# Per-tile normalisation interleaved with the residual update, and a new order of the weight-split steps on VectorE at the block boundaries

A Trainium2 kernel in raw Bass, reviewed for correctness before it was run.

## The reference

~~~python
import math
import jax, jax.numpy as jnp
from jax import lax
import numpy as np
D_MODEL = 1024
BATCH = 1
SEQ = 256
DEPTH = 2
D_SSD = D_MODEL
SSD_HEAD_DIM = 64
SSD_HEADS = D_SSD // SSD_HEAD_DIM
SSD_GROUPS = 4
SSD_HPG = SSD_HEADS // SSD_GROUPS
SSD_STATE = 128
CONV_K = 4
SSD_CHUNK = 128
CONV_CH = D_SSD + 2 * SSD_GROUPS * SSD_STATE
D_GMLP = D_MODEL
GMLP_CHUNK = 128
GMLP_HEADS = 8
GMLP_HEAD_DIM = D_GMLP // GMLP_HEADS
D_MIX = D_SSD + D_GMLP
D_IN = 2 * D_SSD + 2 * SSD_GROUPS * SSD_STATE + SSD_HEADS + 2 * D_GMLP
D_FF = 2816
N_EXPERTS = 8
TOP_K = 2
NORM_EPS = 1e-6
kernel_name = "hybrid_ssd_gmlp_moe_adaln_block"
def rms_norm(x, eps=NORM_EPS):
    x32 = x.astype(jnp.float32)
    y = x32 * lax.rsqrt(jnp.mean(x32 * x32, axis=-1, keepdims=True) + eps)
    return y.astype(x.dtype)
def causal_dwconv(u, w, bias):
    ch = u.shape[-1]
    out = lax.conv_general_dilated(
        u, w[:, None, :].astype(u.dtype), window_strides=(1,), padding=[(CONV_K - 1, 0)],
        dimension_numbers=("NWC", "WIO", "NWC"), feature_group_count=ch)
    return out + bias
def ssd_mixer(z, xs, bm, cm, dt_raw, conv_w, conv_b, dt_bias, a_log, d_skip, norm_w):
    b, l, _ = xs.shape
    nc = l // SSD_CHUNK
    xbc = jax.nn.silu(causal_dwconv(jnp.concatenate([xs, bm, cm], axis=-1), conv_w, conv_b))
    xs, bm, cm = jnp.split(xbc, [D_SSD, D_SSD + SSD_GROUPS * SSD_STATE], axis=-1)
    xh = xs.reshape(b, nc, SSD_CHUNK, SSD_GROUPS, SSD_HPG, SSD_HEAD_DIM)
    bc = bm.reshape(b, nc, SSD_CHUNK, SSD_GROUPS, SSD_STATE).astype(jnp.float32)
    cc = cm.reshape(b, nc, SSD_CHUNK, SSD_GROUPS, SSD_STATE).astype(jnp.float32)
    dt = jax.nn.softplus((dt_raw + dt_bias).astype(jnp.float32))
    dt = dt.reshape(b, nc, SSD_CHUNK, SSD_GROUPS, SSD_HPG)
    a = -jnp.exp(a_log.astype(jnp.float32)).reshape(SSD_GROUPS, SSD_HPG)
    a_cs = jnp.cumsum(dt * a, axis=2)
    xdt = xh.astype(jnp.float32) * dt[..., None]
    causal = jnp.tril(jnp.ones((SSD_CHUNK, SSD_CHUNK), dtype=bool))
    seg = a_cs[:, :, :, None] - a_cs[:, :, None]
    decay = jnp.exp(jnp.where(causal[None, None, :, :, None, None], seg, -jnp.inf))
    cb = jnp.einsum("bcqgn,bcsgn->bcqsg", cc, bc)
    y_diag = jnp.einsum("bcqsg,bcqsge,bcsgep->bcqgep", cb, decay, xdt)
    decay_states = jnp.exp(a_cs[:, :, -1:] - a_cs)
    states = jnp.einsum("bcsgn,bcsge,bcsgep->bcgepn", bc, decay_states, xdt)
    chunk_decay = jnp.exp(a_cs[:, :, -1])
    def step(h, inp):
        s_c, d_c = inp
        return d_c[..., None, None] * h + s_c, h
    h0 = jnp.zeros((b, SSD_GROUPS, SSD_HPG, SSD_HEAD_DIM, SSD_STATE), jnp.float32)
    _, prev = lax.scan(step, h0, (jnp.moveaxis(states, 1, 0), jnp.moveaxis(chunk_decay, 1, 0)))
    prev = jnp.moveaxis(prev, 0, 1)
    y_off = jnp.einsum("bcqgn,bcgepn,bcqge->bcqgep", cc, prev, jnp.exp(a_cs))
    y = y_diag + y_off + xh.astype(jnp.float32) * d_skip.reshape(SSD_GROUPS, SSD_HPG)[:, :, None]
    y = y.reshape(b, l, D_SSD).astype(z.dtype)
    return rms_norm(y * jax.nn.silu(z)) * norm_w
def gmlp_mixer(u, v, ws, bs, v_norm_w, out_norm_w):
    b, l, _ = u.shape
    nc = l // GMLP_CHUNK
    u = jax.nn.gelu(u).reshape(b, nc, GMLP_CHUNK, GMLP_HEADS, GMLP_HEAD_DIM)
    v = jax.nn.gelu(v).reshape(b, nc, GMLP_CHUNK, GMLP_HEADS, GMLP_HEAD_DIM)
    v = rms_norm(v) * v_norm_w.reshape(GMLP_HEADS, GMLP_HEAD_DIM)
    causal = jnp.tril(jnp.ones((GMLP_CHUNK, GMLP_CHUNK), dtype=bool))
    ws_m = jnp.where(causal[None], ws, jnp.zeros_like(ws))
    sv = jnp.einsum("hts,bcshd->bcthd", ws_m, v) + bs.T[None, None, :, :, None]
    y = (u * sv).reshape(b, l, D_GMLP)
    return rms_norm(y) * out_norm_w
def swiglu(h, w_gate, w_up, w_down):
    return (jax.nn.silu(h @ w_gate) * (h @ w_up)) @ w_down
def moe_swiglu(h, router_w, router_b, w_gate, w_up, w_down):
    logits = (h @ router_w + router_b).astype(jnp.float32)
    top_vals, top_idx = lax.top_k(logits, TOP_K)
    probs = jax.nn.softmax(top_vals, axis=-1)
    gates = jnp.sum(jax.nn.one_hot(top_idx, N_EXPERTS, dtype=probs.dtype) * probs[..., None], axis=-2)
    out = jnp.zeros(h.shape, jnp.float32)
    for e in range(N_EXPERTS):
        out = out + gates[..., e:e + 1] * swiglu(h, w_gate[e], w_up[e], w_down[e])
    return out.astype(h.dtype)
def setup_inputs(seed: int = 0) -> dict:
    key = jax.random.key(seed)
    ks = iter(jax.random.split(key, 40))
    n_dense = (DEPTH + 1) // 2
    n_moe = DEPTH // 2
    def nrm(shape, scale):
        return jax.random.normal(next(ks), shape, jnp.float32) * scale
    x = nrm((BATCH, SEQ, D_MODEL), 1.0)
    c = nrm((BATCH, D_MODEL), 1.0)
    ada_w = nrm((DEPTH, D_MODEL, 6 * D_MODEL), 0.5 * D_MODEL ** -0.5)
    ada_b = nrm((DEPTH, 6 * D_MODEL), 0.02)
    w_in = nrm((DEPTH, D_MODEL, D_IN), D_MODEL ** -0.5)
    conv_w = nrm((DEPTH, CONV_K, CONV_CH), CONV_K ** -0.5)
    conv_b = nrm((DEPTH, CONV_CH), 0.02)
    dt0 = jnp.exp(jax.random.uniform(next(ks), (DEPTH, SSD_HEADS), jnp.float32,
                                     math.log(1e-3), math.log(1e-1)))
    dt_bias = dt0 + jnp.log(-jnp.expm1(-dt0))
    a_log = jnp.log(jax.random.uniform(next(ks), (DEPTH, SSD_HEADS), jnp.float32, 1.0, 16.0))
    d_skip = 1.0 + nrm((DEPTH, SSD_HEADS), 0.1)
    ssd_norm_w = 1.0 + nrm((DEPTH, D_SSD), 0.05)
    gmlp_v_norm_w = 1.0 + nrm((DEPTH, D_GMLP), 0.05)
    gmlp_ws = nrm((DEPTH, GMLP_HEADS, GMLP_CHUNK, GMLP_CHUNK), GMLP_CHUNK ** -0.5)
    gmlp_bs = nrm((DEPTH, GMLP_HEADS, GMLP_CHUNK), 0.02)
    gmlp_out_norm_w = 1.0 + nrm((DEPTH, D_GMLP), 0.05)
    w_out = nrm((DEPTH, D_MIX, D_MODEL), D_MIX ** -0.5)
    dense_w_gate = nrm((n_dense, D_MODEL, D_FF), D_MODEL ** -0.5)
    dense_w_up = nrm((n_dense, D_MODEL, D_FF), D_MODEL ** -0.5)
    dense_w_down = nrm((n_dense, D_FF, D_MODEL), D_FF ** -0.5)
    router_w = nrm((n_moe, D_MODEL, N_EXPERTS), D_MODEL ** -0.5)
    router_b = nrm((n_moe, N_EXPERTS), 0.01)
    moe_w_gate = nrm((n_moe, N_EXPERTS, D_MODEL, D_FF), D_MODEL ** -0.5)
    moe_w_up = nrm((n_moe, N_EXPERTS, D_MODEL, D_FF), D_MODEL ** -0.5)
    moe_w_down = nrm((n_moe, N_EXPERTS, D_FF, D_MODEL), D_FF ** -0.5)
    final_norm_w = 1.0 + nrm((D_MODEL,), 0.05)
    return {"x": x, "c": c, "ada_w": ada_w, "ada_b": ada_b, "w_in": w_in,
            "conv_w": conv_w, "conv_b": conv_b, "dt_bias": dt_bias, "a_log": a_log,
            "d_skip": d_skip, "ssd_norm_w": ssd_norm_w, "gmlp_v_norm_w": gmlp_v_norm_w,
            "gmlp_ws": gmlp_ws, "gmlp_bs": gmlp_bs, "gmlp_out_norm_w": gmlp_out_norm_w,
            "w_out": w_out, "dense_w_gate": dense_w_gate, "dense_w_up": dense_w_up,
            "dense_w_down": dense_w_down, "router_w": router_w, "router_b": router_b,
            "moe_w_gate": moe_w_gate, "moe_w_up": moe_w_up, "moe_w_down": moe_w_down,
            "final_norm_w": final_norm_w}
def reference(x, c, ada_w, ada_b, w_in, conv_w, conv_b, dt_bias, a_log, d_skip, ssd_norm_w,
              gmlp_v_norm_w, gmlp_ws, gmlp_bs, gmlp_out_norm_w, w_out, dense_w_gate, dense_w_up,
              dense_w_down, router_w, router_b, moe_w_gate, moe_w_up, moe_w_down, final_norm_w):
    gs = SSD_GROUPS * SSD_STATE
    splits = list(np.cumsum([D_SSD, D_SSD, gs, gs, SSD_HEADS, D_GMLP]))
    cond = jax.nn.silu(c)
    for i in range(DEPTH):
        mod = (cond @ ada_w[i] + ada_b[i])[:, None, :]
        sh1, sc1, g1, sh2, sc2, g2 = jnp.split(mod, 6, axis=-1)
        h = rms_norm(x) * (1.0 + sc1) + sh1
        proj = h @ w_in[i]
        z, xs, bm, cm, dt_raw, u, v = jnp.split(proj, splits, axis=-1)
        y_ssd = ssd_mixer(z, xs, bm, cm, dt_raw, conv_w[i], conv_b[i], dt_bias[i], a_log[i],
                          d_skip[i], ssd_norm_w[i])
        y_gmlp = gmlp_mixer(u, v, gmlp_ws[i], gmlp_bs[i], gmlp_v_norm_w[i], gmlp_out_norm_w[i])
        mix = jnp.concatenate([y_ssd, y_gmlp], axis=-1) @ w_out[i]
        x = x + (1.0 + g1) * mix
        h = rms_norm(x) * (1.0 + sc2) + sh2
        j = i // 2
        if i % 2 == 0:
            f = swiglu(h, dense_w_gate[j], dense_w_up[j], dense_w_down[j])
        else:
            f = moe_swiglu(h, router_w[j], router_b[j], moe_w_gate[j], moe_w_up[j], moe_w_down[j])
        x = x + (1.0 + g2) * f
    return rms_norm(x) * final_norm_w
_drawn_inputs = setup_inputs
def setup_inputs(seed=0):
    import zlib
    import numpy as np
    out = dict(_drawn_inputs(seed))
    spreads = {}
    factors = {'router_b': 3.662}
    for name, (base, spread) in spreads.items():
        noise = np.random.default_rng([zlib.crc32(name.encode()), seed]).standard_normal(out[name].shape)
        drawn = base * np.exp(spread * noise) if base else spread * noise
        out[name] = __import__('jax').numpy.asarray(drawn.astype(out[name].dtype))
    for name, factor in factors.items():
        out[name] = (out[name] * factor).astype(out[name].dtype)
    return out
~~~

## The kernel before

This version passed the check below.

Parts that the change does not touch are left out, as marked.

~~~python
from contextlib import ExitStack
import concourse.bass as bass
from concourse import mybir
F32 = mybir.dt.float32
F32R = mybir.dt.float32r
BF16 = mybir.dt.bfloat16
I32 = mybir.dt.int32
U32 = mybir.dt.uint32
ALU = mybir.AluOpType
ACT = mybir.ActivationFunctionType
AX_X = mybir.AxisListType.X
P = 128
D = 1024
KD = D // P
SEQ = 256
NT = SEQ // P
LAYERS = 2
HEADS = 16
HD = 64
GROUPS = 4
HPG = HEADS // GROUPS
STATE = 128
CONV_K = 4
PAD = CONV_K - 1
XBC = D + 2 * GROUPS * STATE
CX = XBC // P
GH = 8
FF = 2816
EXPERTS = 8
EPS = 1e-6
D_IN = 2 * D + 2 * GROUPS * STATE + HEADS + 2 * D
COL_Z, COL_XBC = 0, D
COL_DT = COL_XBC + XBC
COL_U = COL_DT + HEADS
COL_V = COL_U + D
UNIT = 2048
PANEL = UNIT // KD
RING = 6
LEAD = 3
AHEAD = 2
START = KD
NJ = FF // PANEL
KK = UNIT // D
SEG = 6
JOBS = 14
SMALL = 104
CONVB, SSDW, VNW, ONW = 64, 80, 88, 96
SH1, SC1, G1, SH2, SC2, G2 = range(6)
WIN = 4 * (D // PANEL) + (XBC - D) // PANEL
WOUT = 2 * D // (KK * P)
# ... lines 51 to 59 left out
def hybrid_trunk(nc, x_in, c_in, ada_w, ada_b, w_in, conv_w, conv_b, dt_bias, a_log, d_skip, ssd_norm_w,
                 gmlp_v_norm_w, gmlp_ws, gmlp_bs, gmlp_out_norm_w, w_out, dense_w_gate, dense_w_up,
                 dense_w_down, router_w, router_b, moe_w_gate, moe_w_up, moe_w_down, final_norm_w, out):
    with ExitStack() as ctx:
# ... lines 64 to 79 left out
        x, _ = place("x", [P, NT, D])
        xn, at_xn = place("xn", [P, NT, D])
        y, _ = place("y", [P, NT, D], at=at_xn)
        hTh, at_hTh = place("hTh", [P, KD, SEQ], F32R)
# ... lines 84 to 147 left out
        epsb, _ = place("epsb", [P, 1])
        ss, _ = place("ss", [P, 8])
        table_load, _ = place("table_load", [P, 1])
        vs, _ = place("vs", [P, NT * GH])
        dtt, _ = place("dtt", [P, 10, NT * HEADS])
        zeros, _ = place("zeros", [P, 512], BF16)
        B = [ctx.enter_context(nc.psum_tensor(f"bank{b}", [P, 512], F32)) for b in range(8)]
        def sem(name):
            return ctx.enter_context(nc.semaphore(name))
        landed = [sem(f"landed{s}") for s in range(RING)]
        ada_landed = [sem(f"ada_landed{s}") for s in range(2)]
        (hi_done, split_done, gemm_done, ada_used, mod_ps, mod_done, consts, c_landed, c_ps, small_landed, small_ps, small_used,
         cond_ready, x_landed, rms_done, xn_ready, xT_ps, hT_done, hTh_done, hTl_done, ws_landed, wsT_ps,
         wsT_done, dtw_landed, hv_landed, dt_ps, dt_abs, dt_exp, dA_done, acs_ps, acs_done, acs_exp, proj_evac,
         conv_done, silu_done, bs_landed, v_sq, v_sum, v_ms, v_done, sv_ps, gate_done, gsq_done, gss_ps, grms_done, u_done,
# ... lines 163 to 167 left out
         fn_landed, out_done, stored) = [sem(n) for n in (
            "hi_done split_done gemm_done ada_used mod_ps mod_done consts c_landed c_ps small_landed small_ps small_used "
            "cond_ready x_landed rms_done xn_ready xT_ps hT_done hTh_done hTl_done ws_landed wsT_ps "
            "wsT_done dtw_landed hv_landed dt_ps dt_abs dt_exp dA_done acs_ps acs_done acs_exp proj_evac "
            "conv_done silu_done bs_landed v_sq v_sum v_ms v_done sv_ps gate_done gsq_done gss_ps grms_done u_done "
# ... lines 173 to 178 left out
        def slot(n):
            return (START + n) % RING
        first_win = [0, WIN + WOUT + 3 * NJ]
        first_wout = [f + WIN for f in first_win]
        dense0 = first_wout[0] + WOUT
        moe0 = first_wout[1] + WOUT
        def splits(n):
            return 3 if dense0 <= n < dense0 + 3 * NJ or n >= moe0 else 2
        def first_of(n):
            return max(f for f in (first_win[0], dense0, first_win[1], moe0) if f <= n)
        def pair_number(n):
            return (n - first_of(n)) % splits(n)
# ... lines 191 to 218 left out
        def _(sp):
# ... lines 220 to 248 left out
            for layer in range(LAYERS):
                for i in range(AHEAD):
                    load(first_win[layer] + i, panel(w_in[layer], win_col(i)), KD)
                if layer:
                    sp.wait_ge(x_done, 2)
# ... lines 254 to 258 left out
                for i in range(WIN + LEAD):
                    if AHEAD <= i < WIN:
                        load(first_win[layer] + i, panel(w_in[layer], win_col(i)), KD)
                    for part in early_ada(layer, i - LEAD):
                        load_ada(*part)
                for i in range(WOUT + LEAD):
                    if i < WOUT:
                        load(first_wout[layer] + i, rows(w_out[layer], D * (1 - i // 4) + KK * P * (i % 4)), KK)
                    if layer == 0:
                        for part in late_ada(i - LEAD):
                            load_ada(*part)
                if layer == 0:
# ... lines 271 to 275 left out
                    def load_pair(i, seg_of):
                        for b in range(2):
# ... lines 278 to 281 left out
                            for k in range(4):
                                load_ada(*seg_of(b), 4 * (1 - b) + k)
                    load_pair(0, lambda b: ((0, G2), (1, SH1))[b])
                    with sp.Fori(1, NJ // 2) as i:
                        load_pair(i, lambda b: (1, i - 1 + b))
                    load(dense0 + 3 * NJ - 1, rows(dn, (NJ - 1) * PANEL), KK)
            sp.dma_start(rw[:], router_w[0].rearrange("(k p) e -> p k e", p=P)).then_inc(r_landed, 16)
# ... lines 289 to 326 left out
            for t in range(NT):
                sp.wait_ge(out_done, t + 1)
                sp.dma_start(out[0, t * P:(t + 1) * P, :], xn[:, t]).then_inc(stored, 16)
            sp.wait_ge(stored, 16 * NT)
        @block.gpsimd
# ... lines 332 to 380 left out
        def _(act):
# ... lines 382 to 394 left out
            def root_mean(n):
                act.activation(table_load[:], epsb[:], ACT.Sqrt)
                for t in range(NT):
                    if n:
                        act.wait_ge((x_tile, x_done)[t], n)
                    o.link(act.activation(xn[:, t], x[:, t], ACT.Square, accum_out=ss[:, t:t + 1]))
                    act.activation(ss[:, 2 + t:3 + t], ss[:, t:t + 1], ACT.Sqrt, bias=epsb[:, 0:1], scale=1.0 / D).then_inc(rms_done, 1)
            def turned_hi(n):
                for b in range(4):
# ... lines 404 to 415 left out
            for layer in range(LAYERS):
                g0 = first_win[layer]
                if layer == 0:
                    root_mean(norm)
                    hi(g0)
                    hi(g0 + 1)
                else:
                    hi(g0)
                    hi(g0 + 1)
                    root_mean(norm)
                turned_hi(2 * layer)
# ... lines 427 to 431 left out
                for i in range(WIN):
                    act.wait_ge(gemm_done, g0 + i + 1)
                    ps = B[i % 2]
                    if i < 8:
# ... lines 436 to 449 left out
                    if i < WIN - 1:
                        hi(g0 + i + 2)
                    if i == 1:
                        act.wait_ge(dt_abs, layer + 1)
# ... lines 454 to 491 left out
                for h in range(GH):
                    act.wait_ge(u_done, 4 * layer + h // 2 + 1)
                    act.activation(mgh[:, h], u[:, h], ACT.Copy, scale=pcol[:, layer, ONW + h:ONW + h + 1]).then_inc(mgh_done, 1)
                hi(first_wout[layer] + 1)
                act.wait_ge(yz_done, layer + 1)
                for t in range(NT):
                    o.step(act.activation(z[:, t], y[:, t], ACT.Square, accum_out=ss[:, 4 + t:5 + t]))
                act.wait_ge(act_order, o.n)
                act.activation(ss[:, 6:8], ss[:, 4:6], ACT.Sqrt, bias=epsb[:, 0:1], scale=1.0 / D).then_inc(yms_done, 1)
                for i in range(2, WOUT):
                    hi(first_wout[layer] + i)
                    if i == 3:
                        for k in range(KD):
# ... lines 505 to 507 left out
                    if i == 5:
                        gb_evac(2 * layer)
                after = dense0 if layer == 0 else moe0
                hi(after)
                root_mean(norm)
                hi(after + 1)
                norm += 1
                if layer == 0:
# ... lines 516 to 586 left out
        def _(pe):
# ... lines 588 to 641 left out
            def turn_x(n):
                for t in range(NT):
                    pe.wait_ge(xn_ready, NT * n + t + 1)
                    for k in range(KD):
                        ins = pe.transpose(B[4 + k // 2][:, (k % 2 * NT + t) * P:(k % 2 * NT + t + 1) * P], xn[:, t, k * P:k * P + P], ident[:])
                        if t == NT - 1 and k % 2:
                            ins.then_inc(xT_ps, 1)
# ... lines 649 to 667 left out
            for layer in range(LAYERS):
                if layer:
                    turn_x(2 * layer)
                g0 = first_win[layer]
                def segments(i):
                    pe.wait_ge(decin_done, 8 * layer + i + 1)
# ... lines 674 to 704 left out
                for i in range(WIN):
                    if i >= 2:
                        pe.wait_ge(proj_evac, WIN * layer + i - 1)
                    if i < 8 or 12 <= i < 16:
                        turned(g0 + i, B[i % 2], h_ready(8 * layer) if i == 0 else None)
                    else:
                        natural(g0 + i, 0, lambda t: B[i % 2][:, t * PANEL:(t + 1) * PANEL], hTh, hTl, NT)
                    if i == 0:
                        pe.wait_ge(dtw_landed, 16 * (layer + 1))
# ... lines 714 to 777 left out
                pe.wait_ge(y_done, 4 * (layer + 1))
                for i in range(WOUT):
                    if i < 4:
                        pe.wait_ge(mgl_done, GH * layer + KK * (i + 1))
                    sh, sl = (mgh, mgl) if i < 4 else (msh, msl)
                    deep(first_wout[layer] + i, 0, sh, sl, KK * (i % 4), NT, i == 0, i == WOUT - 1)
                    if i == 1:
                        pe.wait_ge(yn_done, layer + 1)
# ... lines 786 to 804 left out
                def gate_up(n, F, turn, xh, xl, nt, between, incoming=None, ready=None):
                    pe.wait_ge(sg_done, F)
                    natural(n, turn, lambda t: B[0][:, t * PANEL:(t + 1) * PANEL], xh, xl, nt, ready)
                    if between is not None:
                        turn_product(between, nt)
                    if incoming is not None:
                        gather(incoming)
                    pe.wait_ge(act_done, F)
                    natural(n + 1, turn, lambda t: B[1][:, t * PANEL:(t + 1) * PANEL], xh, xl, nt)
                if layer == 0:
                    gate_up(dense0, 0, 0, hTh, hTl, NT, None, None, h_ready(4))
# ... lines 816 to 844 left out
            def gather(job):
# ... lines 846 to 849 left out
                for k in range(KD):
                    for t in range(NT):
                        pe.matmul(B[6 + k // 4][:, k % 4 * P:k % 4 * P + P], xn[:, t, k * P:k * P + P], pick[:, t], start=(t == 0), stop=(t == NT - 1), skip_group_check=True)
                for t in range(NT):
                    ins = pe.transpose(B[3][:, t * P:t * P + P], pick[:, t], ident[:])
# ... lines 855 to 864 left out
            def moe_iter(n, F, turn, xb, start=False, last=False, incoming=None, ended=None):
                gate_up(n, F, turn, jobh[xb], jobl[xb], 1, F - 1, incoming)
                if ended is not None:
                    scatter(ended, 1 - xb, 0)
                pe.wait_ge(actT_done, F)
                deep(n + 2, turn, actTh, actTl, 0, 1, start, last)
                if ended is not None:
                    scatter(ended, 1 - xb, 1)
            gather(0)
            clear_acc(1)
            pe.wait_ge(table_done, 1)
            pairs = pe.value_load(table[0:1, 0:1], min_val=4, max_val=6)
            pe.wait_ge(jobl_done, 1)
            gate_up(moe0, NJ, 0, jobh[0], jobl[0], 1, None)
            with pe.Fori(0, pairs) as m:
                for b in range(2):
                    job, n0, F0, turn = 2 * m + b, moe0 + 2 + 33 * b, NJ + 22 * m + NJ * b, NJ * m
                    moe_iter(n0, F0 + 1, turn, b, start=True, ended=job - 1)
                    moe_iter(n0 + 3, F0 + 2, turn, b, incoming=job + 1)
                    n0 += 6
                    with pe.Fori(0, 4) as i:
                        for c in range(2):
                            moe_iter(n0 + 3 * c, F0 + 2 * i + c + 3, turn + i, b)
                    pe.wait_ge(jobl_done, job + 2)
                    moe_iter(n0 + 24, F0 + NJ, turn, 1 - b, last=True)
            for t in range(NT):
                scatter(2 * pairs - 1, 1, t)
        @block.vector
        def _(dve):
            o = Order(dve, dve_order)
            link, step = o.link, o.step
            def lo(n, turn=0):
                dve.wait_ge(hi_done, n + 1 + RING * turn)
                h, l = pair_of(n)
                dve.tensor_tensor(l, raw[:, slot(n)], h.bitcast(F32), ALU.subtract).then_inc(split_done, 1)
            def ada(layer, seg, k):
                a = 8 * (SEG * layer + seg - 2) + k
                half = 4 * (SEG * layer + seg - 2) + k // 2
                dve.wait_ge(ada_landed[k % 2], 16 * half + 16)
                if k == 0:
                    dve.wait_ge(mod_ps, SEG * layer + seg)
                    dve.tensor_scalar(acc[:], adaw[:, 0], cond[:, 0:1], None, ALU.mult).then_inc(ada_used, 1)
                else:
                    dve.wait_ge(ada_used, a)
                    dve.scalar_tensor_tensor(acc[:], adaw[:, k % 2], cond[:, k:k + 1], acc[:], ALU.mult, ALU.add).then_inc(ada_used, 1)
            def mod_evac(s):
                dve.wait_ge(mod_ps, s + 1)
                dve.tensor_tensor(mod[:, bass.ds(s, 1)].rearrange("p a k -> p (a k)"), B[3][:, 0:KD], abcol[:, bass.ds(s * KD, KD)], ALU.add).then_inc(mod_done, 1)
            def normalise(n):
                for t in range(NT):
                    dve.wait_ge(rms_done, NT * n + t + 1)
                    link(dve.reciprocal(ss[:, 2 + t:3 + t], ss[:, 2 + t:3 + t]))
                    dve.tensor_scalar(xn[:, t], x[:, t], ss[:, 2 + t:3 + t], None, ALU.mult).then_inc(xn_ready, 1)
            def modulate(n, layer, shift, scale, low=True):
                dve.wait_ge(mod_done, SEG * layer + scale + 1)
                link(dve.tensor_scalar(mod[:, SEG * layer + scale], mod[:, SEG * layer + scale], 1.0, None, ALU.add))
                def low_part(b):
                    dve.wait_ge(hTh_done, 4 * n + b + 1)
                    dve.tensor_tensor(hTl[:, 2 * b:2 * b + 2], hT[:, 2 * b:2 * b + 2], hTh[:, 2 * b:2 * b + 2].bitcast(F32), ALU.subtract).then_inc(hTl_done, 1)
                for b in range(4):
                    dve.wait_ge(xT_ps, 4 * n + b + 1)
                    for kk in range(2):
                        k = 2 * b + kk
                        ins = dve.tensor_scalar(hT[:, k], B[4 + b][:, kk * SEQ:kk * SEQ + SEQ], mod[:, SEG * layer + scale, k:k + 1],
                                                mod[:, SEG * layer + shift, k:k + 1], ALU.mult, ALU.add)
                    ins.then_inc(hT_done, 1)
                    if low and b:
                        low_part(b - 1)
                if low:
                    low_part(3)
            def make_diag(n, layer, seg):
                dve.wait_ge(mod_done, SEG * layer + seg + 1)
                for k in range(KD):
                    ins = dve.tensor_scalar(diag[:, k], ident[:], mod[:, SEG * layer + seg, k:k + 1], None, ALU.mult)
                ins.then_inc(diag_done, 1)
            def residual(n, source, tmp, ended=None, between=None):
                dve.wait_ge(gb_done, n + 1)
                for q in range(4):
                    t, half = divmod(q, 2)
                    if ended is not None and q == 0:
                        dve.wait_ge(tile_done, n + 1)
                    if ended is not None and q == 2:
                        dve.wait_ge(gemm_done, ended)
                    if between is not None and q == 2:
                        between()
                        dve.wait_ge(scat_done, 4 * pairs + 3)
                    if q == 3:
                        dve.wait_ge(x_tile, n + 1)
                    link(dve.scalar_tensor_tensor(tmp(q), gbc[:, half * 512:half * 512 + 512], 1.0, source(q), ALU.add, ALU.mult))
                    ins = dve.tensor_tensor(x[:, t, half * 512:half * 512 + 512], x[:, t, half * 512:half * 512 + 512], tmp(q), ALU.add)
                    if q % 2:
                        ins.then_inc((x_tile, x_done)[t], 1)
                    else:
                        step(ins)
            def scratch(q):
                return diag[:, 4 * (q % 2):4 * (q % 2) + 4].rearrange("p k n -> p (k n)")
            dve.wait_ge(consts, 1)
            dve.wait_ge(cond_ready, 1)
            for k in range(START):
                dve.wait_ge(landed[k % RING], 16 * (k // RING + 1))
                if k == 0:
                    dve.tensor_scalar(acc0[:], raw[:, 0], cond[:, 0:1], None, ALU.mult).then_inc(split_done, 1)
                else:
                    dve.wait_ge(split_done, k)
                    dve.scalar_tensor_tensor(acc0[:], raw[:, k % RING], cond[:, k:k + 1], acc0[:], ALU.mult, ALU.add).then_inc(split_done, 1)
                if k == 5:
                    normalise(0)
            dve.wait_ge(small_ps, 1)
            for layer in range(LAYERS):
                dve.tensor_copy(pcol[:, layer], B[2][:, 2 * layer * P:2 * layer * P + SMALL])
                dve.tensor_copy(abcol[:, layer * SEG * KD:(layer + 1) * SEG * KD], B[2][:, (2 * layer + 1) * P:(2 * layer + 1) * P + SEG * KD]).then_inc(small_used, 1)
            dve.wait_ge(small_used, LAYERS)
            lo(first_win[0])
            dve.wait_ge(mod_ps, 2)
            dve.tensor_tensor(mod[:, 0:2].rearrange("p a k -> p (a k)"), B[3][:, 0:2 * KD], abcol[:, 0:2 * KD], ALU.add).then_inc(mod_done, 2)
            norm = 0
            for layer in range(LAYERS):
                g0 = first_win[layer]
                if layer:
                    normalise(2 * layer)
                    lo(g0 + 1)
                modulate(2 * layer, layer, SH1, SC1)
                if layer == 0:
                    lo(g0 + 1)
                T = [dtt[:, n] for n in range(10)]
                def gather_y(i):
                    c, g = divmod(i, GROUPS)
                    yt = y[:, c, g * 256:g * 256 + 256]
                    dve.wait_ge(yd_ps, 8 * layer + (i | 1) + 1)
                    ins = dve.tensor_tensor(yt, yt, B[4 + i // 2 % 2][:, i % 2 * 256:i % 2 * 256 + 256], ALU.add)
                    if c:
                        link(ins)
                        dve.wait_ge(yo_ps, layer + 1)
                        link(dve.tensor_tensor(yoff[:].rearrange("p (e d) -> p e d", e=HPG), B[6 + g // 2][:, g % 2 * 256:g % 2 * 256 + 256].rearrange("p (e d) -> p e d", e=HPG),
                                               T[5][:, HEADS + g * HPG:HEADS + (g + 1) * HPG].unsqueeze(2).broadcast_to([P, HPG, HD]), ALU.mult))
                        ins = dve.tensor_tensor(yt, yt, yoff[:], ALU.add)
                    if i % 2:
                        ins.then_inc(y_done, 1)
                    else:
                        step(ins)
                def segment(i):
                    dve.wait_ge(seg_ps, 8 * layer + i + 1)
                    if i >= 2:
                        dve.wait_ge(yd_ps, 8 * layer + i - 1)
                    for e in range(HPG):
                        h = i // GROUPS * HEADS + i % GROUPS * HPG + e
                        ins = dve.tensor_scalar(dec[:, i % 2, e], B[2][:, e * P:e * P + P], T[4][:, h:h + 1], 0.0, ALU.subtract, ALU.min)
                    ins.then_inc(seg_done, 1)
                def gate_heads(b):
                    dve.wait_ge(bs_landed, 16 * (layer + 1))
                    dve.wait_ge(sv_ps, 4 * layer + b + 1)
                    dve.wait_ge(proj_evac, WIN * layer + 13 + b)
                    for h in (2 * b, 2 * b + 1):
                        tmp = gtmp[:, h % 2].rearrange("p (c t) -> p c t", c=NT)
                        link(dve.scalar_tensor_tensor(tmp, B[3][:, h % 2 * SEQ:h % 2 * SEQ + SEQ].rearrange("p (c t) -> p c t", c=NT),
                                                      pcol[:, layer, VNW + h:VNW + h + 1], bsb[:, h].unsqueeze(1).broadcast_to([P, NT, P]), ALU.mult, ALU.add))
                        ins = dve.tensor_tensor(u[:, h].rearrange("p (c t) -> p c t", c=NT), u[:, h].rearrange("p (c t) -> p c t", c=NT), tmp, ALU.mult)
                        if h % 2:
                            ins.then_inc(gate_done, 1)
                        else:
                            step(ins)
                for i in range(WIN):
                    if i < WIN - 1:
                        lo(g0 + i + 2)
                    if i == 1:
                        dve.wait_ge(dt_ps, layer + 1)
                        dve.wait_ge(hv_landed, 48 * (layer + 1))
                        link(dve.tensor_tensor(T[0].rearrange("p (c h) -> p c h", c=NT), B[2][:, 0:NT * HEADS].rearrange("p (c h) -> p c h", c=NT),
                                               hv[:, 0].unsqueeze(1).broadcast_to([P, NT, HEADS]), ALU.add))
                        link(dve.tensor_scalar(T[1], T[0], -1.0, None, ALU.mult))
                        dve.tensor_tensor(T[1], T[0], T[1], ALU.max).then_inc(dt_abs, 1)
                    if i == 8:
                        dve.wait_ge(dt_exp, 2 * layer + 2)
                        link(dve.tensor_scalar(T[3], T[1], 2.0, None, ALU.add))
                        link(dve.reciprocal(T[3], T[3]))
                        link(dve.tensor_tensor(T[3], T[3], T[1], ALU.mult))
                        link(dve.tensor_tensor(T[4], T[3], T[3], ALU.mult))
# ... lines 1042 to 1095 left out
                    if i == 14:
                        dve.wait_ge(v_ms, layer + 1)
                        link(dve.reciprocal(vs[:], vs[:]))
                        vh = v[:].rearrange("p t (h d) -> p (t h) d", d=P)
                        dve.tensor_tensor(vh, vh, vs[:].unsqueeze(2).broadcast_to([P, NT * GH, P]), ALU.mult).then_inc(v_done, 1)
# ... lines 1101 to 1103 left out
                        gather_y(i - 15)
                        gather_y(i - 14)
                gather_y(6)
                gather_y(7)
                dve.wait_ge(grms_done, layer + 1)
                link(dve.reciprocal(rroot[:], B[0][:, 0:SEQ]))
                def gated_low(h):
                    dve.wait_ge(mgh_done, GH * layer + h + 1)
                    dve.wait_ge(u_done, 4 * layer + h // 2 + 1)
                    dve.scalar_tensor_tensor(mgl[:, h], u[:, h], pcol[:, layer, ONW + h:ONW + h + 1], mgh[:, h].bitcast(F32), ALU.mult, ALU.subtract).then_inc(mgl_done, 1)
                for b in range(4):
                    dve.tensor_tensor(u[:, 2 * b:2 * b + 2], u[:, 2 * b:2 * b + 2], rroot[:].unsqueeze(1).broadcast_to([P, 2, SEQ]), ALU.mult).then_inc(u_done, 1)
                    if b:
                        gated_low(2 * b - 2)
                        gated_low(2 * b - 1)
                gated_low(6)
                gated_low(7)
                lo(first_wout[layer] + 1)
                dve.wait_ge(y_done, 4 * (layer + 1))
                dve.wait_ge(proj_evac, WIN * (layer + 1))
                for t in range(NT):
                    ins = dve.tensor_tensor(y[:, t], y[:, t], z[:, t], ALU.mult)
                    if t < NT - 1:
                        step(ins)
                ins.then_inc(yz_done, 1)
                dve.wait_ge(yms_done, layer + 1)
                link(dve.reciprocal(ss[:, 6:8], ss[:, 6:8]))
                for t in range(NT):
                    ins = dve.tensor_scalar(y[:, t], y[:, t], ss[:, 6 + t:7 + t], None, ALU.mult)
                    if t < NT - 1:
                        step(ins)
                ins.then_inc(yn_done, 1)
                for i in range(WOUT):
                    if i >= 2:
                        lo(first_wout[layer] + i)
                    if i == 3:
                        for k in range(KD):
                            dve.wait_ge(msh_done, KD * layer + k // 2 * 2 + 2)
                            ins = dve.scalar_tensor_tensor(msl[:, k], B[k // 2][:, k % 2 * SEQ:k % 2 * SEQ + SEQ], pcol[:, layer, SSDW + k:SSDW + k + 1],
                                                           msh[:, k].bitcast(F32), ALU.mult, ALU.subtract)
                        ins.then_inc(msl_done, 1)
                        make_diag(2 * layer, layer, G1)
                    if layer == 0:
                        if i == 7:
                            mod_evac(SC2)
                        for part in late_ada(i):
                            ada(*part)
                after = dense0 if layer == 0 else moe0
                lo(after)
                residual(2 * layer, lambda q: B[4 + q][:], scratch, first_wout[layer] + WOUT)
                normalise(2 * layer + 1)
                if layer == 0:
                    lo(after + 1)
                modulate(2 * layer + 1, layer, SH2, SC2, low=(layer == 0))
                if layer:
                    lo(after + 1)
                    dve.wait_ge(x_done, 3)
                    make_diag(3, 1, G2)
                if layer == 0:
                    for k in range(2, 4):
                        ada(0, G2, k)
                def product(n, F, turn, nt):
                    dve.wait_ge(sg_done, F + 1)
                    dve.wait_ge(gemm_done, n + RING * turn)
                    dve.tensor_tensor(actn[:, 0:nt], gate[:, 0:nt], B[1][:].rearrange("p (t n) -> p t n", t=NT)[:, 0:nt], ALU.mult).then_inc(act_done, 1)
                def turned_low(F, nt):
                    dve.wait_ge(actTh_done, F + 1)
                    dve.tensor_tensor(actTl[:, :, 0:nt * P], B[2][:].rearrange("p (k t) -> p k t", k=KK)[:, :, 0:nt * P],
                                      actTh[:, :, 0:nt * P].bitcast(F32), ALU.subtract).then_inc(actT_done, 1)
                if layer == 0:
                    with dve.Fori(0, NJ // 2) as i:
                        for b in range(2):
                            n, F = dense0 + 2 + 3 * b, 2 * i + b + 1
                            lo(n, i)
                            if b == 1:
                                mod_evac(SEG - 1 + i)
                            ada(0, SEG - 1 + i + b, 4 * (1 - b))
                            ada(0, SEG - 1 + i + b, 4 * (1 - b) + 1)
                            lo(n + 1, i)
                            product(n, F - 1, i, NT)
                            ada(0, SEG - 1 + i + b, 4 * (1 - b) + 2)
                            lo(n + 2, i)
                            turned_low(F - 1, NT)
                            ada(0, SEG - 1 + i + b, 4 * (1 - b) + 3)
                    make_diag(1, 0, G2)
                    product(dense0 + 3 * NJ - 1, NJ - 1, 0, NT)
                    lo(dense0 + 3 * NJ - 1)
                    turned_low(NJ - 1, NT)
                    lo(first_win[1])
                    residual(1, lambda q: B[4 + q][:], scratch, dense0 + 3 * NJ)
            DIFF, P1, MX, MASK, GATE, OH, POS, CNT, RANK, SEL = (rt[:, 0:2], rt[:, 2:4], rt[:, 16:32], rt[:, 32:48], rt[:, 48:64],
                                                               rt[:, 64:80], rt[:, 80:96], rt[:, 96:104], rt[:, 104:112], rt[:, 112:120])
            LG, IX, JP, JG, JE, CUR, TMP8, NOV, TMP = (rt[:, 120:136], rt[:, 136:152], rt[:, 152:180], rt[:, 180:208], rt[:, 208:224],
                                                  rt[:, 224:228], rt[:, 228:236], rt[:, 236:240], rt[:, 240:256])
            def v3(a):
                return a.rearrange("p (t e) -> p t e", t=NT)
            link(dve.memset(rt[:], 0.0))
            link(dve.memset(JP, -1.0))
            dve.wait_ge(lg_ps, 1)
            link(dve.tensor_tensor(v3(LG), B[2][:, 0:16].rearrange("p (t e) -> p t e", t=NT), rb[:].unsqueeze(1).broadcast_to([P, NT, EXPERTS]), ALU.add))
            for t in range(NT):
                link(dve.max(MX[:, 8 * t:8 * t + 8], LG[:, 8 * t:8 * t + 8]))
                link(dve.max_index(tix[:, t], MX[:, 8 * t:8 * t + 8], LG[:, 8 * t:8 * t + 8]))
            link(dve.tensor_copy(v3(IX), tix[:]))
            dve.tensor_tensor(DIFF, v3(MX)[:, :, 1], v3(MX)[:, :, 0], ALU.subtract).then_inc(rdiff, 1)
            dve.wait_ge(rexp, 1)
            link(dve.tensor_scalar(P1, DIFF, 1.0, None, ALU.add))
            link(dve.reciprocal(P1, P1))
            link(dve.tensor_tensor(DIFF, DIFF, P1, ALU.mult))
            i8b = i8[:].unsqueeze(1).broadcast_to([P, NT, EXPERTS])
            def over_experts(a):
                return a.unsqueeze(2).broadcast_to([P, NT, EXPERTS])
            link(dve.tensor_tensor(v3(MASK), i8b, over_experts(v3(IX)[:, :, 0]), ALU.is_equal))
            step(dve.tensor_tensor(v3(OH), i8b, over_experts(v3(IX)[:, :, 1]), ALU.is_equal))
            link(dve.tensor_tensor(v3(GATE), v3(MASK), over_experts(P1), ALU.mult))
            step(dve.tensor_tensor(v3(TMP), v3(OH), over_experts(DIFF), ALU.mult))
            dve.tensor_tensor(MASK, MASK, OH, ALU.add).then_inc(mask_done, 1)
            dve.wait_ge(dve_order, o.n)
            link(dve.tensor_tensor(GATE, GATE, TMP, ALU.add))
            dve.wait_ge(mask_done, 1)
            dve.wait_ge(pos_ps, 1)
            link(dve.scalar_tensor_tensor(POS, B[2][:, 16:32], 1.0, MASK, ALU.add, ALU.mult))
            link(dve.tensor_scalar(POS, POS, -1.0, None, ALU.add))
            JP3, JG3 = (a.rearrange("p (t j) -> p t j", t=NT) for a in (JP, JG))
            link(dve.tensor_copy(JP3[:, :, 0:8], v3(POS)))
            def make_pick(job):
                link(dve.tensor_copy(CUR[:, 0:2].unsqueeze(2), JP3[:, :, bass.ds(job, 1)]))
                for t in range(NT):
                    ins = dve.tensor_scalar(pick[:, t], slots[:], CUR[:, t:t + 1], None, ALU.is_equal)
                    if t < NT - 1:
                        step(ins)
                ins.then_inc(pick_done, 1)
            make_pick(0)
            link(dve.tensor_scalar(CNT, B[2][:, 32:40], float(P), None, ALU.is_gt))
            for e in range(1, EXPERTS):
                link(dve.tensor_tensor(RANK[:, e:e + 1], RANK[:, e - 1:e], CNT[:, e - 1:e], ALU.add))
            link(dve.tensor_tensor(NOV[:, 0:1], RANK[:, 7:8], CNT[:, 7:8], ALU.add))
# ... lines 1241 to 1269 left out
            def moe_iter(n, F, turn, ended=None, ended_before=None, incoming=None, begun=False):
                if not begun:
                    lo(n, turn)
                if ended_before is None:
                    lo(n + 1, turn)
                    product(n, F - 1, turn, 1)
                else:
                    product(n, F - 1, turn, 1)
                    add_rows(ended_before, 1)
                    make_pick(incoming)
                    lo(n + 1, turn)
                if ended is not None:
                    job_out(ended)
                lo(n + 2, turn)
                turned_low(F - 1, 1)
                if ended is not None:
                    add_rows(ended, 0)
            IN, OUT = 2, 1
# ... lines 1288 to 1297 left out
            with dve.Fori(0, pairs) as m:
                o.n = done + 2 * (IN + OUT) * m
                for b in range(2):
# ... lines 1301 to 1303 left out
                    n0 += 6
                    lo(n0, turn)
                    job_in(job + 1, 1 - b)
                    moe_iter(n0, F0 + 3, turn, begun=True)
# ... lines 1308 to 1316 left out
            dve.wait_ge(scat_done, 4 * pairs + 2)
            residual(3, lambda q: mixed[:, q // 2, q % 2 * 512:q % 2 * 512 + 512], scratch,
                     between=lambda: add_rows(2 * pairs - 1, 1))
            dve.wait_ge(fn_landed, 16)
            for t in range(NT):
                dve.wait_ge(rms_done, 4 * NT + t + 1)
                link(dve.reciprocal(ss[:, 2 + t:3 + t], ss[:, 2 + t:3 + t]))
                dve.scalar_tensor_tensor(xn[:, t], x[:, t], ss[:, 2 + t:3 + t], fnw[:], ALU.mult, ALU.mult).then_inc(out_done, 1)
_INS = ["x", "c", "ada_w", "ada_b", "w_in", "conv_w", "conv_b", "dt_bias", "a_log", "d_skip", "ssd_norm_w",
        "gmlp_v_norm_w", "gmlp_ws", "gmlp_bs", "gmlp_out_norm_w", "w_out", "dense_w_gate", "dense_w_up",
        "dense_w_down", "router_w", "router_b", "moe_w_gate", "moe_w_up", "moe_w_down", "final_norm_w"]
def kernel(**inputs):
# ... lines 1329 to 1333 left out
    for name in _INS:
        a = np.ascontiguousarray(inputs[name])
        arrays[f"in_{name}"] = a
        args.append(nc.dram_tensor(f"in_{name}", a.shape, mybir.dt.from_np(a.dtype), kind="ExternalInput").ap())
    out = nc.dram_tensor("out", (1, SEQ, D), F32, kind="ExternalOutput").ap()
# ... lines 1339 to 1342 left out
~~~

## The change

The change shortens the path from a residual update to the next block's first matmul. `normalise` now handles one token tile. Tile 0 is normalised inside `residual`, before the last quarter of tile 1, so ScalarE's statistics and TensorE's transposes of tile 0 overlap the rest of the residual. The `lo` weight splits move behind the residual and normalisation, since they are not needed until the modulated activations are ready.

~~~diff
--- before.py
+++ after.py
@@ -909,13 +909,12 @@
                     dve.scalar_tensor_tensor(acc[:], adaw[:, k % 2], cond[:, k:k + 1], acc[:], ALU.mult, ALU.add).then_inc(ada_used, 1)
             def mod_evac(s):
                 dve.wait_ge(mod_ps, s + 1)
                 dve.tensor_tensor(mod[:, bass.ds(s, 1)].rearrange("p a k -> p (a k)"), B[3][:, 0:KD], abcol[:, bass.ds(s * KD, KD)], ALU.add).then_inc(mod_done, 1)
-            def normalise(n):
-                for t in range(NT):
-                    dve.wait_ge(rms_done, NT * n + t + 1)
-                    link(dve.reciprocal(ss[:, 2 + t:3 + t], ss[:, 2 + t:3 + t]))
-                    dve.tensor_scalar(xn[:, t], x[:, t], ss[:, 2 + t:3 + t], None, ALU.mult).then_inc(xn_ready, 1)
+            def normalise(n, t):
+                dve.wait_ge(rms_done, NT * n + t + 1)
+                link(dve.reciprocal(ss[:, 2 + t:3 + t], ss[:, 2 + t:3 + t]))
+                dve.tensor_scalar(xn[:, t], x[:, t], ss[:, 2 + t:3 + t], None, ALU.mult).then_inc(xn_ready, 1)
             def modulate(n, layer, shift, scale, low=True):
                 dve.wait_ge(mod_done, SEG * layer + scale + 1)
                 link(dve.tensor_scalar(mod[:, SEG * layer + scale], mod[:, SEG * layer + scale], 1.0, None, ALU.add))
                 def low_part(b):
@@ -948,8 +947,10 @@
                     if between is not None and q == 2:
                         between()
                         dve.wait_ge(scat_done, 4 * pairs + 3)
                     if q == 3:
+                        if n < 3:
+                            normalise(n + 1, 0)
                         dve.wait_ge(x_tile, n + 1)
                     link(dve.scalar_tensor_tensor(tmp(q), gbc[:, half * 512:half * 512 + 512], 1.0, source(q), ALU.add, ALU.mult))
                     ins = dve.tensor_tensor(x[:, t, half * 512:half * 512 + 512], x[:, t, half * 512:half * 512 + 512], tmp(q), ALU.add)
                     if q % 2:
@@ -967,9 +968,10 @@
                 else:
                     dve.wait_ge(split_done, k)
                     dve.scalar_tensor_tensor(acc0[:], raw[:, k % RING], cond[:, k:k + 1], acc0[:], ALU.mult, ALU.add).then_inc(split_done, 1)
                 if k == 5:
-                    normalise(0)
+                    normalise(0, 0)
+                    normalise(0, 1)
             dve.wait_ge(small_ps, 1)
             for layer in range(LAYERS):
                 dve.tensor_copy(pcol[:, layer], B[2][:, 2 * layer * P:2 * layer * P + SMALL])
                 dve.tensor_copy(abcol[:, layer * SEG * KD:(layer + 1) * SEG * KD], B[2][:, (2 * layer + 1) * P:(2 * layer + 1) * P + SEG * KD]).then_inc(small_used, 1)
@@ -980,13 +982,12 @@
             norm = 0
             for layer in range(LAYERS):
                 g0 = first_win[layer]
                 if layer:
-                    normalise(2 * layer)
-                    lo(g0 + 1)
+                    normalise(2 * layer, 1)
+                    lo(g0)
                 modulate(2 * layer, layer, SH1, SC1)
-                if layer == 0:
-                    lo(g0 + 1)
+                lo(g0 + 1)
                 T = [dtt[:, n] for n in range(10)]
                 def gather_y(i):
                     c, g = divmod(i, GROUPS)
                     yt = y[:, c, g * 256:g * 256 + 256]
@@ -1148,16 +1149,14 @@
                             mod_evac(SC2)
                         for part in late_ada(i):
                             ada(*part)
                 after = dense0 if layer == 0 else moe0
+                residual(2 * layer, lambda q: B[4 + q][:], scratch, first_wout[layer] + WOUT)
+                normalise(2 * layer + 1, 1)
                 lo(after)
-                residual(2 * layer, lambda q: B[4 + q][:], scratch, first_wout[layer] + WOUT)
-                normalise(2 * layer + 1)
-                if layer == 0:
-                    lo(after + 1)
                 modulate(2 * layer + 1, layer, SH2, SC2, low=(layer == 0))
+                lo(after + 1)
                 if layer:
-                    lo(after + 1)
                     dve.wait_ge(x_done, 3)
                     make_diag(3, 1, G2)
                 if layer == 0:
                     for k in range(2, 4):
@@ -1188,9 +1187,8 @@
                     make_diag(1, 0, G2)
                     product(dense0 + 3 * NJ - 1, NJ - 1, 0, NT)
                     lo(dense0 + 3 * NJ - 1)
                     turned_low(NJ - 1, NT)
-                    lo(first_win[1])
                     residual(1, lambda q: B[4 + q][:], scratch, dense0 + 3 * NJ)
             DIFF, P1, MX, MASK, GATE, OH, POS, CNT, RANK, SEL = (rt[:, 0:2], rt[:, 2:4], rt[:, 16:32], rt[:, 32:48], rt[:, 48:64],
                                                                rt[:, 64:80], rt[:, 80:96], rt[:, 96:104], rt[:, 104:112], rt[:, 112:120])
             LG, IX, JP, JG, JE, CUR, TMP8, NOV, TMP = (rt[:, 120:136], rt[:, 136:152], rt[:, 152:180], rt[:, 180:208], rt[:, 208:224],
~~~

## The check

The check is the build for the chip, then a run in the instruction-level simulator with its race detector on. The run must end, and the outputs must be finite and agree with the reference within bounds. The ways it can end:

A. it passes
B. a data race: two accesses to the same memory (SBUF, PSUM or DRAM) that nothing orders, a PSUM bank conflict among them
C. a semaphore race: a wait that different increments can meet, or an increment or clear that is not ordered with a wait and can change what the wait sees
D. deadlock or hang: instructions wait on each other for ever, whether the build finds the cycle, the simulator stops, or the run times out
E. NaN or inf turns up in an output or on the way
F. wrong values: finite, but they differ from the reference by more than the check allows
G. a read of memory that was never written or still holds another tile's data, or an access out of bounds
H. the build refuses the kernel: no space, an operand or instruction that the hardware rules do not allow, or a check of the builder such as low-precision accumulation
I. the chip stops the program with an error

## The review, before the run

**PSUM banks 4 to 7 (least trusted).** `residual(0)`, `residual(1)` and `residual(2)` take `source = lambda q: B[4 + q][:]`, so quarter 3 reads all 512 columns of `B[7]`. The next user of these banks is `turn_x`. It writes `B[4 + k // 2][:, (k % 2 * NT + t) * P:...]`; for t = 0 and k = 6, 7 that is columns 0..127 and 256..383 of `B[7]`.

The only wait in `turn_x` is `pe.wait_ge(xn_ready, NT * n + t + 1)`. Before the change, every increment of `xn_ready` came after the whole residual, at the norms that follow one (1 to 3). Quarter 3's read is wrapped in `link`, which appears to wait for its completion, so the read was ordered before the transposes.

Now `normalise(n + 1, 0)` sits at `if q == 3:`, ahead of the `scalar_tensor_tensor` that reads `source(3)`. Numbers for `residual(1)`:
- Quarter 1 raises `x_tile` to 2, and ACT's `root_mean(2)` brings `rms_done` to 5.
- VectorE writes `xn[:, 0]`, raising `xn_ready` to 5.
- TensorE in `if layer: turn_x(2 * layer)` waits for exactly 5 and starts on tile 0.
- VectorE has yet to read `B[7]`.

The later signals, `x_done` and the second `xn_ready`, gate only tile 1's transposes. Nothing shown on TensorE waits for quarter 3 before tile 0's k = 6. TensorE must do six transposes first, so the read may usually win in time, but that is not an order. The PSUM page of the Trainium skill also makes TensorE and VectorE on one bank and quadrant a collision. `residual(0)` and `residual(2)` have the same pattern, although the TensorE lines before `turn_x(1)` and `turn_x(3)` are not shown.

`B[4]` to `B[6]` are safe: the reads of quarters 0 to 2 are each linked before `normalise` runs.

**Deadlock.** Quarter 3 now waits on `rms_done` = 2(n+1)+1. ACT needs only `x_tile` for that, and quarter 1 has already raised it. ACT's preceding `hi(after)`, or `hi(g0)` and `hi(g0 + 1)`, should need only landed weights and finished matmuls. `hi` is not shown, but nothing visible makes it depend on the delayed `lo`. ACT's second half waits `x_done`, which quarter 3 supplies later. No cycle is found.

**Order of `split_done`.** With WIN = 20, WOUT = 8 and NJ = 11, the units are dense0 = 28, first_win[1] = 61 and moe0 = 89. VectorE still splits 28, 29, then 30 onward; 61, 62, 63 onward; and 89, 90. None is dropped or doubled. `lo(first_win[1])` became `lo(g0)` in layer 1.

**Ring loads.** With RING = 6, the loads of the next units depend on older splits already done. The residual itself needs no later load.

**`xn`, `x` and `ss`.** `xn[:, 0]` is written by ACT's Square before `rms_done`, then by VectorE. `x[:, 0]` is complete at `x_tile`. ACT's tile 1 statistics use `ss[:, 1]`, `ss[:, 3]` and `xn[:, 1]`, disjoint from tile 0. The alias of `y` with `xn` meets the same ACT write condition as before.

**Scratch.** `scratch(3)` reuses quarter 1's half of `diag`; `wait_ge(x_tile, n + 1)` still precedes the write.

**Counts.** `xn_ready` rises twice per norm, from quarter 3 and from the explicit `normalise(..., 1)`. `if n < 3` keeps the final norm on its own path. `normalise(0, 0)` and `normalise(0, 1)` reproduce the old start.

**Numerics, shapes and build.** The arithmetic and operands are unchanged, and no operand form is new. The static `link` count moves with the instructions.

Chances: A 9%, B 83%, C 1%, D 3%, E 0.5%, F 2%, G 0.5%, H 0.5%, I 0.5%.
Forecast: B

## The result

The version failed with a data race.

~~~text
PsumBankConflict: PSUM bank conflict (core 0): PE WRITE(bank7) and the earlier DVE READ(bank7) both use PSUM bank 7, partitions 0-31, and nothing orders them: the earlier instruction is DVE instruction #278 and engine PE is only synchronized with DVE instructions through #277. Two engines may not access one 2048-byte PSUM bank within the same 32-partition quadrant at the same time, reads included and whether or not their bytes overlap (here partitions 0-127 on DVE and 0-127 on PE): the bank is one single-ported RAM per partition and the hardware does not arbitrate. On trn2 the NEFF runs to completion and NRT reports TRAINIUM_NC_ERROR_TYPE_PSUM_COLLISION (NRT_EXEC_COMPLETED_WITH_ERR, code 1004), a colliding read can return corrupted data and a colliding Activation or DVE write is mostly dropped; measured for every pairing of a PE write, an Activation read or write and a DVE read or write in one block, clean across quadrants and across banks. Order the two with a semaphore wait, or put them on different banks. (neuron-cc's scheduler fences such pairs, in a pass concourse does not run; Tile serializes the accesses to each PSUM bank.)
Prior Instruction I-7173 : DVE TensorScalarPtr wait:S[x_tile]>=1 out=[dt.float32@diag_74_set+512:[[1024, 128], [1, 512]]] in=[dt.float32@gbc_73_set+512:[[1024, 128], [1, 512]], 1, dt.float32@bank7_set:[[512, 128], [1, 512]]] op0=AluOpType.add reverse0=False op1=AluOpType.mult reverse1=False apply_transpose=False is_tensor_scalar_addr=False is_scalar_tensor_tensor=True is_tensor_tensor_scan=False negate_second_output=False  update:S[dve_order]++1
Current Instruction I-3602 :  PE Matmult out=[dt.float32@bank7_set:[[512, 128], [1, 128]]] in=[dt.float32@ident_110_set:[[128, 128], [1, 128]], dt.float32@xn_55_set+768:[[2048, 128], [1, 128]]] start_tensor_calc=True stop_tensor_calc=True is_transpose=True tile_size=(128, 128) tile_position=(0, 0) 
~~~

## The repair

A later version passed the same check. Against the failing version:

~~~diff
--- before.py
+++ after.py
@@ -942,22 +942,22 @@
                     t, half = divmod(q, 2)
                     if ended is not None and q == 0:
                         dve.wait_ge(tile_done, n + 1)
                     if ended is not None and q == 2:
                         dve.wait_ge(gemm_done, ended)
                     if between is not None and q == 2:
                         between()
                         dve.wait_ge(scat_done, 4 * pairs + 3)
                     if q == 3:
-                        if n < 3:
-                            normalise(n + 1, 0)
                         dve.wait_ge(x_tile, n + 1)
                     link(dve.scalar_tensor_tensor(tmp(q), gbc[:, half * 512:half * 512 + 512], 1.0, source(q), ALU.add, ALU.mult))
+                    if q == 3 and n < 3:
+                        normalise(n + 1, 0)
                     ins = dve.tensor_tensor(x[:, t, half * 512:half * 512 + 512], x[:, t, half * 512:half * 512 + 512], tmp(q), ALU.add)
                     if q % 2:
                         ins.then_inc((x_tile, x_done)[t], 1)
                     else:
                         step(ins)
             def scratch(q):
                 return diag[:, 4 * (q % 2):4 * (q % 2) + 4].rearrange("p k n -> p (k n)")
             dve.wait_ge(consts, 1)
             dve.wait_ge(cond_ready, 1)
~~~

## Why

**The fault.** `residual` reads its source in four quarters, and for n = 0 to 2 the source is `lambda q: B[4 + q][:]`. Quarter 3 therefore reads all 512 columns of `B[7]`. The change put `normalise(n + 1, 0)` at the head of the `if q == 3:` block, before that read:

`link(dve.scalar_tensor_tensor(tmp(q), gbc[...], 1.0, source(q), ALU.add, ALU.mult))`

`normalise` ends by raising `xn_ready`. That semaphore is what `turn_x` waits for: `pe.wait_ge(xn_ready, NT * n + t + 1)`. Before the change it carried two meanings at norms 1 to 3, each of which follows a residual. One is that `xn[:, t]` is written. The other, never stated, is that VectorE has finished with banks 4 to 7, because the old `normalise` of those norms ran after the whole residual. The change kept the first meaning and dropped the second for tile 0.

**The trip in the message.** The prior instruction waits `S[x_tile]>=1`, so n = 0 and this is `residual(0)`. Its operands are `bank7_set` with 512 columns, `gbc` from column 512, and the half of `diag` at offset 512, which is quarter 3.

The current instruction is a transpose from `xn` at offset 768. 768 = 6 * 128, so t = 0 and k = 6. Its output is `B[4 + 6 // 2]`, that is `B[7]`, at column (0 * 2 + 0) * 128 = 0. The events are:

1. Quarter 1 raises `x_tile` to 1, and ScalarE's statistics for tile 0 raise `rms_done`.
2. VectorE writes `xn[:, 0]` inside `normalise(1, 0)` and raises `xn_ready`.
3. VectorE issues quarter 3's read of `B[7]`.
4. TensorE, released by step 2, transposes k = 0 to 5 into `B[4]` to `B[6]`, then k = 6 into `B[7]`.

Nothing orders steps 3 and 4. The tool says that PE is synchronized "through #277", while the read is #278. The instruction just before the read in code order is the `tensor_scalar` that raises `xn_ready`, which fits #277; the match is inferred from the code.

**The repair.** The call moves to just after the linked `scalar_tensor_tensor`, under `if q == 3 and n < 3:`. `link` raises `dve_order`, as the message shows, and code elsewhere relies on it to wait. For example, `link(dve.reciprocal(...))` is followed at once by an instruction that uses the result. The read of `B[7]` is thus complete before the `tensor_scalar` in `normalise` raises `xn_ready`.

This cures the fault: the semaphore TensorE already waits on once more covers the read. What remains of quarter 3 is the `tensor_tensor` into `x[:, 1, 512:1024]`, which reads `diag` and `x` and no PSUM. Tile 0's transposes can still overlap that add.

Because the code is shared, n = 1 and n = 2 are covered too. `residual(3)` takes its source from `mixed` and is excluded by `n < 3`.

`dve.wait_ge(x_tile, n + 1)` now stands before `normalise` instead of after it. That move plays no part, because quarter 1 has already raised the count. The moved `lo` calls are untouched by the repair and passed with it, so they are not the fault.

**Not settled.** The run reported only n = 0. Whether n = 1 and n = 2 would each be flagged was not run. The definition of `link` and the TensorE lines before `turn_x(1)` are left out above. The message does show that, whatever those lines hold, no wait covers the read.

## On a chip

Yes, whenever the transpose overlaps or overtakes the read. The Trainium skill's PSUM page says that a TensorE write and a VectorE read in one bank and quadrant at the same time are not arbitrated, end with status 1004 and can give the reader wrong data. By the code, a transpose that came first would also overwrite columns of `B[7]` still needed for the residual; how often the two would meet on a chip is not shown.

## The review in hindsight

The review named the cause and chose the right letter. The deciding step was to ask what `xn_ready` had guaranteed before the change beyond the data in `xn`: "Before the change, every increment of `xn_ready` came after the whole residual." It also computed that tile 0's transposes for k = 6 and 7 land in `B[7]`, and found no other wait in the TensorE lines shown to cover quarter 3's read.

It also refused to take the six earlier transposes as an order: "the read may usually win in time, but that is not an order."

The worked numbers were for `residual(1)`, whereas the run tripped first on `residual(0)`. The review had said that the latter has the same pattern and that its TensorE lines were not shown, so this is no real flaw. Clearing `B[4]` to `B[6]` by the linked reads of quarters 0 to 2 agrees with the repair, which only brings quarter 3 under the same rule.

## What to carry to other kernels

When a signal is moved earlier to gain overlap, list everything that its old position implied, not only the data it is named for. A "ready" semaphore often also tells the consumer that the producer has finished reading the buffer or bank the consumer will write. For PSUM, check the last read of each bank against the first write that the earlier signal now releases. Place the signal after that read has completed; a head start of several instructions on another bank is not an order.
